# Transformer block: dilated attention, spatial gating unit and gated feed-forward network

A Trainium2 kernel in Tile, and a series of changes to it. Each change is traced through the code, then its result is given.

The 2048 tokens are handled as `NM = 4` blocks of 512; every fp32 matmul operand is split into a high and a low float32r part, and in the projections, gates and scores three products accumulate in PSUM. Projections run as Python generators built on `group`, which fills four `psd` banks and evacuates them through ScalarE and VectorE, while gates, transposes and scores share the two `qk` slots of `psq`. `_merge` interleaves two generators by step weights, so the projections of later blocks are traced between the steps of the attention `heads`. K, Q, V, weight splits and intermediate results pass through DRAM scratch tiles such as `kT`, `qT`, `vD` and `wc`. Semaphores follow from the order in which the code writes and reads each tile, and a tile waits for a slot of its tag until an earlier holder has had its last access.

## The inputs

The reference program's inputs, by name, type and shape:

~~~text
x: float32 [1, 2048, 1024]
positions: int32 [1, 2048]
pre_mix_norm: float32 [1, 1024]
w_in: float32 [1, 1024, 2560]
sgu_ln_gain: float32 [1, 512]
sgu_ln_bias: float32 [1, 512]
sgu_w_spatial: float32 [1, 8, 128, 128]
sgu_b_spatial: float32 [1, 8, 128]
attn_out_norm: float32 [1, 512]
sgu_out_norm: float32 [1, 512]
w_out: float32 [1, 1024, 1024]
post_mix_norm: float32 [1, 1024]
pre_ffn_norm: float32 [1, 1024]
w_gate: float32 [1, 1024, 2816]
w_up: float32 [1, 1024, 2816]
w_down: float32 [1, 2816, 1024]
post_ffn_norm: float32 [1, 1024]
~~~

## The kernel

This version passes the check below. Parts that the changes do not touch are left out, as marked.

~~~python
from contextlib import ExitStack
from itertools import islice
import numpy as np
import concourse.bass as bass
import concourse.tile as tile
from concourse import mybir
from concourse.masks import make_identity
F32 = mybir.dt.float32
F32R = mybir.dt.float32r
I32 = mybir.dt.int32
AF = mybir.ActivationFunctionType
ALU = mybir.AluOpType
PSUM = bass.MemoryType.PSUM
DRAM = bass.MemoryType.DRAM
P = 128
SEQ = 2048
DM = 1024
NM = 4
TB = 512
NH = 8
HD = 64
DFF = 2816
NFF = DFF // P
KT = DM // P
NEG = -1.0e30
RMS_EPS = 1e-6
LN_EPS = 1e-5
PI = float(np.float32(3.1415925))
def _two_pi_parts(bits, n):
    rest, parts = 2.0 * np.pi, []
    for _ in range(n):
        e = np.floor(np.log2(rest))
        q = 2.0 ** (e - bits + 1)
        part = np.floor(rest / q) * q
        parts.append(float(part))
        rest -= part
    return parts + [float(np.float32(rest))]
def shape_constants():
    i = np.arange(P)
    d = i[None, :] - i[:, None]
    ln2 = 8.0 * np.log(2.0)
    def logmul(dl):
        m = ((dl >= 0) & (dl <= 128)).astype(int) + ((dl >= 0) & (dl % 4 == 0)).astype(int)
        return np.where(m == 0, NEG, np.where(m == 1, 0.0, ln2))
    m0, m1, m2 = (logmul(d + 128 * k) for k in range(3))
    q = np.arange(256)
    r, nq, ii = q // 64, (q // 32) % 2, q % 32
    dt = nq[None, :] * 128 + 4 * ii[None, :] + r[None, :] - i[:, None]
    p1 = np.where((dt >= 0) & (dt <= 128), 0.0, NEG)
    tril = (i[None, :] <= i[:, None]).astype(np.float64)
    freq = np.float32(500000.0) ** (-np.arange(0, 16, 2, dtype=np.float32) / np.float32(16))
    fcol = np.repeat(freq, 16)[:, None]
    return np.ascontiguousarray(
        np.concatenate([m2, m2, m1, m2, m0, m0, m1, p1, tril, fcol], axis=1).astype(np.float32))
W_RAW = 4
HP_W = 1000
HP_E = 1000
HP_Q = 200
HP_O = 100
HP_P = -20
LATE_TAIL = 4
WARM = 24
W_KEPT = 4
HOLD = 15
SU_AT = 1
XR = 2
PV_LAG = 1
GATE_LAG = 1
PV_BUF = 3
R1 = 1.2
R2 = 1.1
W_SPL = 4
C_S4A = 0
C_S4B = 512
C_P1 = 896
C_TRIL = 1152
C_FREQ = 1280
C_W = 1281
class Body:
    def __init__(self, tc, ctx, t):
        self.tc, self.nc, self.ctx, self.t = tc, tc.nc, ctx, t
        self.const = ctx.enter_context(tc.tile_pool(name="const", bufs=1))
        self.dram = ctx.enter_context(tc.tile_pool(name="scr", bufs=1, space=DRAM))
        self.psd = ctx.enter_context(tc.tile_pool(name="psd", bufs=4, space=PSUM))
        self.psq = ctx.enter_context(tc.tile_pool(name="psq", bufs=2, space=PSUM))
        self.psv = ctx.enter_context(tc.tile_pool(name="psv", bufs=2, space=PSUM))
        self.wp = ctx.enter_context(tc.tile_pool(name="wp", bufs=1))
        self.tiny = ctx.enter_context(tc.tile_pool(name="tiny", bufs=1))
        d = self.dram
        self.kT = [[d.tile([512, TB], F32, name=f"kT{m}_{s}") for s in range(2)] for m in range(NM)]
        self.qT = [[d.tile([512, TB], F32, name=f"qT{m}_{s}") for s in range(2)] for m in range(NM)]
        self.vD = [d.tile([NH, TB, P], F32, name=f"vD{m}") for m in range(NM)]
        self.wc = [[[d.tile([P, 512], F32, name=f"wc{c}_{k}_{s}") for s in range(2)] for k in range(KT)]
                   for c in range(5)]
        self.seen = [False] * 5
        self.h = [None] * NM
        self.su = {}
        self.r0 = [None] * NM
        self.r1 = [None] * NM
        self.fD = [d.tile([NFF, P, TB], F32, name=f"fD{m}") for m in range(NM)]
        self.aT = [d.tile([4, P, TB], F32, name=f"aT{m}") for m in range(NM)]
        self.sT = [d.tile([4, P, TB], F32, name=f"sT{m}") for m in range(NM)]
        self.x1 = [d.tile([TB, DM], F32, name=f"x1_{m}") for m in range(NM)]
        self.rA = [d.tile([2 * TB], F32, name=f"rA{x}") for x in range(2)]
    def dma(self, out, in_):
        if out.dtype == F32R:
            out = out.bitcast(F32)
        if in_.dtype == F32R:
            in_ = in_.bitcast(F32)
        self.nc.sync.dma_start(out, in_)
    def rstd(self, ss, n, inv_n, eps, name, parts=P):
        v = self.nc.vector
        a = self.tiny.tile([parts, n], F32, name=name + "_a", tag="rs_a", bufs=3, padded_shape=[P, 32])
        y = self.tiny.tile([parts, n], F32, name=name + "_y", tag="rs_y", bufs=6, padded_shape=[P, 32])
        w = self.tiny.tile([parts, n], F32, name=name + "_w", tag="rs_w", bufs=3, padded_shape=[P, 32])
        v.tensor_scalar(a, ss, inv_n, eps, ALU.mult, ALU.add)
        v.tensor_scalar(y.bitcast(I32), a.bitcast(I32), 1, None, ALU.logical_shift_right)
        v.tensor_scalar(y.bitcast(I32), y.bitcast(I32), -1, 0x5F3759DF, ALU.mult, ALU.add)
        for _ in range(3):
            v.scalar_tensor_tensor(w, y, -0.5, y, ALU.mult, ALU.mult)
            v.tensor_tensor(w, w, a, ALU.mult)
            v.scalar_tensor_tensor(y, w, 1.5, y, ALU.add, ALU.mult)
        return y
    def wtile(self, src, perm=False, shape=None, save=None, pool=None, bufs=None):
        nc = self.nc
        pool, bufs = (pool, bufs) if pool else (self.wp, W_SPL)
        raw = self.wp.tile([P, 512], F32, name="w_raw", tag="w_raw", bufs=W_RAW)
        hi = pool.tile([P, 512], F32R, name="w_hi", tag="w_hi", bufs=bufs)
        lo = pool.tile([P, 512], F32R, name="w_lo", tag="w_lo", bufs=bufs)
        dst = raw if shape is None else raw.rearrange("p (a b) -> p a b", a=shape)
        self.dma(dst, src)
        if perm:
            rv = raw.rearrange("p (h a d) -> p a h d", h=8, a=8)
            hv = hi.rearrange("p (a h d) -> p a h d", h=8, a=8)
            lv = lo.rearrange("p (a h d) -> p a h d", h=8, a=8)
        else:
            rv, hv, lv = raw, hi, lo
        with self.tc.high_priority(HP_W):
            nc.scalar.copy(hv, rv)
            nc.vector.tensor_tensor(lv, rv, hv.bitcast(F32), ALU.subtract)
        if save is not None:
            self.dma(save[0], hi)
            self.dma(save[1], lo)
        return hi, lo
    def wcached(self, saved):
        nc = self.nc
        hi = self.wp.tile([P, 512], F32R, name="w_hi", tag="w_hi", bufs=W_SPL)
        lo = self.wp.tile([P, 512], F32R, name="w_lo", tag="w_lo", bufs=W_SPL)
        self.dma(hi, saved[0])
        self.dma(lo, saved[1])
        return hi, lo
    def group(self, nk, load, mms, evac, tail=2):
        nc = self.nc
        banks = [self.psd.tile([P, 512], F32, name="d", tag="d") for _ in range(4)]
        def emit(k, w, b):
            ops = mms(k, w, b)
            for j, (lhsT, rhs) in enumerate(ops):
                nc.tensor.matmul(banks[b], lhsT, rhs, start=(k == 0 and j == 0),
                                 stop=(k == nk - 1 and j == len(ops) - 1))
        for k in range(nk - tail):
            w = load(k)
            for b in range(4):
                emit(k, w, b)
            yield
        ws = [load(k) for k in range(nk - tail, nk)]
        for b in range(4):
            for k in range(nk - tail, nk):
                emit(k, ws[k - nk + tail], b)
            with self.tc.high_priority(HP_E):
                evac(b, banks[b])
            yield
    def setup(self, pool):
        nc = self.nc
        c = self.const
        self.ident = c.tile([P, P], F32, name="ident")
        make_identity(nc, self.ident)
        self.su_pool = pool
    def setup_gains(self):
        nc, t, c, pool = self.nc, self.t, self.const, self.su_pool
        self.gT = c.tile([P, 40], F32, name="gT")
        gl = pool.tile([40, P], F32, name="gl")
        for off, name, n in ((0, "pre_mix_norm", 8), (8, "attn_out_norm", 4), (12, "sgu_out_norm", 4),
                             (16, "pre_ffn_norm", 8)):
            self.dma(gl[off:off + n], t[name].rearrange("o (k p) -> (o k) p", p=P))
        self.dma(gl[24:32], t["sgu_b_spatial"][0])
        ps = self.psq.tile([P, 512], F32, name="qk", tag="qk")
        nc.tensor.transpose(ps[:, 0:32], gl[0:32], self.ident[0:32, 0:32])
        nc.scalar.copy(self.gT[:, 0:32], ps[:, 0:32])
    def consts(self, pool):
        self.cst = self.const.tile([P, C_TRIL], F32, name="cst")
        self.cs0 = pool.tile([P, C_W - C_TRIL], F32, name="cs0")
        self.dma(self.cs0, self.t["consts"][:, C_TRIL:C_W])
    def trig(self, pool):
        nc, t, v = self.nc, self.t, self.nc.vector
        pi = pool.tile([P, P], I32, name="pos_i")
        for i in range(8):
            self.dma(pi[16 * i:16 * i + 16], t["positions"].rearrange("o (g t) -> (o g) t", t=P))
        a = pool.tile([P, P], F32, name="ang")
        k = pool.tile([P, P], F32, name="ang_k")
        v.tensor_copy(a, pi)
        v.tensor_scalar(a, a, self.cs0[:, C_FREQ - C_TRIL:C_FREQ - C_TRIL + 1], None, ALU.mult)
        magic = 12582912.0
        for scale, nparts in ((2048.0, 4), (1.0, 3)):
            v.tensor_scalar(k, a, float(1.0 / (2 * np.pi * scale)), magic, ALU.mult, ALU.add)
            v.tensor_scalar(k, k, -magic, None, ALU.add)
            for part in _two_pi_parts(7, nparts):
                v.scalar_tensor_tensor(a, k, -part * scale, a, ALU.mult, ALU.add)
        v.tensor_scalar(a, a, PI, -PI, ALU.min, ALU.max)
        nc.scalar.activation(k, a, AF.Abs)
        v.tensor_scalar(k, k, -1.0, float(np.pi / 2), ALU.mult, ALU.add)
        s = pool.tile([P, P], F32, name="sin_t")
        c = pool.tile([P, P], F32, name="cos_t")
        nc.scalar.activation(s, a, AF.Sin)
        nc.scalar.activation(c, k, AF.Sin)
        self.cosD = self.dram.tile([8, SEQ], F32, name="cosD")
        self.sinD = self.dram.tile([8, SEQ], F32, name="sinD")
        for src, dst in ((s, self.sinD), (c, self.cosD)):
            self.dma(dst.rearrange("i (g t) -> (i g) t", t=P), src)
    def spatial(self, pool):
        nc = self.nc
        w = pool.tile([P, 8, P], F32, name="wsp")
# ... lines 222 to 224 left out
        wsh = pool.tile([P, 8, P], F32R, name="wsh")
        wsl = pool.tile([P, 8, P], F32R, name="wsl")
        for half in range(2):
            ps = self.psq.tile([P, 512], F32, name="qk", tag="qk")
# ... lines 229 to 234 left out
        self.wsD = self.dram.tile([P, 2, 8, P], F32, name="wsD")
        self.dma(self.wsD[:, 0], wsh)
        self.dma(self.wsD[:, 1], wsl)
    def prep(self, src, pool, tag, gcol, hi, lo, r=None, first=False):
        nc = self.nc
        def load(n):
            xs[n] = pool.tile([P, 4, 512], F32, name="xs", tag=tag[0], bufs=tag[1])
            for j in range(4):
                self.dma(xs[n][:, j, :], src[j * P:(j + 1) * P, 512 * n:512 * n + 512])
                yield
        xs = [None, None]
        if r is None:
            ss = self.tiny.tile([P, 2, 4], F32, name="ss", tag="ss", bufs=4)
            if first:
                drain(load(0), load(1))
                self.setup_gains()
            for n in range(2):
# ... lines 252 to 255 left out
            if first:
                ps = self.psq.tile([P, 512], F32, name="qk", tag="qk")
# ... lines 258 to 261 left out
        for n in range(2):
# ... lines 263 to 266 left out
            for kt in range(4 * n, 4 * n + 4):
                ps = self.psq.tile([P, 512], F32, name="qk", tag="qk")
# ... lines 269 to 275 left out
    def stats(self, m, pool):
        nc = self.nc
        ss = self.tiny.tile([P, 2, 4], F32, name="ss", tag="ss", bufs=4)
        for n in range(2):
            for j in range(4):
                xr = pool.tile([P, 512], F32, name="xst", tag="xst", bufs=2)
                self.dma(xr, self.t["x"][0, m * TB + j * P:m * TB + (j + 1) * P, 512 * n:512 * n + 512])
                nc.scalar.activation(self.junk, xr, AF.Square, accum_out=ss[:, n, j:j + 1])
                yield
        nc.vector.tensor_tensor(ss[:, 0, :], ss[:, 0, :], ss[:, 1, :], ALU.add)
        r = self.rstd(ss[:, 0, :], 4, 1.0 / DM, RMS_EPS, "nr")
        self.r0[m] = self.tiny.tile([P, 4], F32, name="r0", tag="r0", bufs=2)
        nc.vector.tensor_copy(self.r0[m], r)
    def ip_load(self, c):
        first, self.seen[c] = not self.seen[c], True
        if not first:
            return lambda k: self.wcached(self.wc[c][k])
        w_in = self.t["w_in"][0].rearrange("(k p) c -> k p c", p=P)
        return lambda k: self.wtile(w_in[k, :, c * 512:(c + 1) * 512], save=self.wc[c][k])
    def ip_load2(self, c, pool):
        self.seen[c] = True
        w_in = self.t["w_in"][0].rearrange("(k p) c -> k p c", p=P)
        kept = {}
        def load(k):
            pb = (pool, W_KEPT) if k >= W_SPL else (None, None)
            kept[k] = self.wtile(w_in[k, :, c * 512:(c + 1) * 512], perm=c < 2, pool=pb[0], bufs=pb[1])
            return kept[k]
        def again(k):
            for i in range(2):
                self.dma(self.wc[c][k][i], kept[k][i])
            return kept.pop(k)
        return load, again
    def ip_tiles(self, m, pool):
        self.h[m] = [[pool.tile([P, TB], F32R, name=n, tag=n, bufs=KT) for _ in range(KT)] for n in ("hh", "hl")]
        return self.h[m]
    def ip_start(self, m, pool, first=False):
        hh, hl = self.ip_tiles(m, pool)
        yield from self.prep(self.t["x"][0, m * TB:(m + 1) * TB], self.ip, ("big", 4), 0, hh, hl, self.r0[m], first)
    def tok(self, m):
        hh, hl = self.h[m]
        def mms(k, w, b):
            s = slice(b * P, (b + 1) * P)
            return ((hh[k][:, s], w[0]), (hh[k][:, s], w[1]), (hl[k][:, s], w[0]))
        return mms
    def feat(self, m):
        hh, hl = self.h[m]
        def mms(k, w, b):
            s = slice(b * P, (b + 1) * P)
            return ((w[0][:, s], hh[k]), (w[0][:, s], hl[k]), (w[1][:, s], hh[k]))
        return mms
    def rotary(self, m, pool, tabs, n=1):
        rows = slice(m * TB, (m + 1) * TB)
        cs = pool.tile([P, TB], F32, name="cs", tag="cs", bufs=n)
        sn = pool.tile([P, TB], F32, name="sn", tag="sn", bufs=n)
        for half in range(2):
            for dst, src in ((cs, self.cosD), (sn, self.sinD)):
                self.dma(dst[64 * half:64 * half + 64], src[:, rows].unsqueeze(0).broadcast_to([8, 8, TB]))
        tabs[m] = cs, sn
    def ip_kq(self, m, sec, load, tabs):
        nc, pool, v = self.nc, self.ip, self.nc.vector
        scr = (self.qT, self.kT)[sec][m]
        def evac(b, ps):
            cs, sn = tabs[m]
            oh = pool.tile([P, TB], F32R, name="io", tag="io", bufs=4)
            ol = pool.tile([P, TB], F32R, name="io", tag="io", bufs=4)
            if sec == 0:
                ohv, olv, src = self.s4(oh), self.s4(ol), self.i4(ps)
            else:
                ohv, olv, src = oh, ol, ps
            if b == 0:
                u = pool.tile([P, TB], F32, name="rot", tag="io", bufs=4)
                w = pool.tile([P, TB], F32, name="rot", tag="io", bufs=4)
                v.scalar_tensor_tensor(u[0:64], ps[64:128], -1.0, sn[64:128], ALU.mult, ALU.mult)
                v.tensor_tensor(u[64:128], ps[0:64], sn[0:64], ALU.mult)
                v.tensor_tensor(w, ps, cs, ALU.mult)
                v.tensor_tensor(w, w, u, ALU.add)
                src = self.i4(w) if sec == 0 else w
            nc.scalar.copy(ohv, src)
            v.tensor_tensor(olv, src, ohv.bitcast(F32), ALU.subtract)
            self.dma(scr[0][b * P:(b + 1) * P, :], oh)
            self.dma(scr[1][b * P:(b + 1) * P, :], ol)
        yield from self.group(KT, load, self.feat(m), evac)
    def ip_v(self, m, load):
        nc, pool, v = self.nc, self.ip, self.nc.vector
        def evac(b, ps):
            pv = ps.rearrange("p (h e d) -> p h e d", h=4, e=2)
            for e in range(2):
                vo = pool.tile([P, 4, 2, HD], F32R, name="io", tag="io", bufs=4)
                nc.scalar.copy(vo[:, :, e, :], pv[:, :, e, :])
                v.tensor_tensor(vo[:, :, 1 - e, :], pv[:, :, e, :], vo[:, :, e, :].bitcast(F32), ALU.subtract)
                self.dma(self.vD[m][e::2, b * P:(b + 1) * P, :].rearrange("h p d -> p h d"),
                         vo.rearrange("p h s d -> p h (s d)"))
        yield from self.group(KT, load, self.tok(m), evac)
    def ip_qkv(self, m):
        tabs = {}
        self.rotary(m, self.ip, tabs)
        yield from self.ip_kq(m, 1, self.ip_load(1), tabs)
        yield from self.ip_kq(m, 0, self.ip_load(0), tabs)
        yield from self.ip_v(m, self.ip_load(2))
    def ip_s(self, m, load, big=None):
        nc, pool, v = self.nc, self.ip, self.nc.vector
        big, bufs = big or (pool, 4)
        lng = pool.tile([P, 512], F32, name="lng", tag="cs", bufs=1)
        lnb = pool.tile([P, 512], F32, name="lnb", tag="sn", bufs=1)
        self.dma(lng, self.t["sgu_ln_gain"][0].partition_broadcast(P))
        self.dma(lnb, self.t["sgu_ln_bias"][0].partition_broadcast(P))
        part = self.su[m] = {}
        vs = [None] * 4
        st = self.tiny.tile([P, 4, 3], F32, name="st", tag="st", bufs=2)
        def evac(b, ps):
            vs[b] = pool.tile([P, 512], F32, name="vs", tag="io", bufs=4)
            nc.scalar.activation(vs[b], ps, AF.Gelu, accum_out=st[:, b, 0:1])
            v.tensor_scalar(st[:, b, 1:2], st[:, b, 0:1], -1.0 / 512, None, ALU.mult)
            nc.scalar.activation(self.junk, vs[b], AF.Square, bias=st[:, b, 1:2], accum_out=st[:, b, 2:3])
            if b < 3:
                return
            r = self.rstd(st[:, :, 2], 4, 1.0 / 512, LN_EPS, "ln")
            vh, vl = (big.tile([P, 4, 512], F32R, name=n, tag="big", bufs=bufs) for n in ("vh", "vl"))
            part["vh"], part["vl"] = vh, vl
            for j in range(4):
                v.scalar_tensor_tensor(vs[j], vs[j], st[:, j, 1:2], lng, ALU.add, ALU.mult)
                v.scalar_tensor_tensor(vs[j], vs[j], r[:, j:j + 1], lnb, ALU.mult, ALU.add)
                nc.scalar.copy(vh[:, j, :], vs[j])
                v.tensor_tensor(vl[:, j, :], vs[j], vh[:, j, :].bitcast(F32), ALU.subtract)
        yield from self.group(KT, load, self.tok(m), evac)
    def ip_u(self, m, load):
        part = self.su[m]
        def evac(b, ps):
            if b == 0:
                part["ug"] = self.ip.tile([P, 4, 512], F32, name="ug", tag="big", bufs=4)
            self.nc.scalar.activation(part["ug"][:, b, :], ps, AF.Gelu)
        yield from self.group(KT, load, self.tok(m), evac)
    def ip_su(self, m):
        yield from self.ip_s(m, self.ip_load(4))
        yield from self.ip_u(m, self.ip_load(3))
    def ip_gate(self, m):
        nc, pool, v = self.nc, self.ip, self.nc.vector
        part = self.su.pop(m)
        vh, vl, ug = part["vh"], part["vl"], part["ug"]
        ws = pool.tile([P, 2, 8, P], F32R, name="ws", tag="big", bufs=4)
        self.dma(ws, self.wsD)
        for _ in range(GATE_LAG):
            yield
        for g2 in range(4):
            ps = self.psq.tile([P, 512], F32, name="qk", tag="qk")
            for gg in range(2):
                g = 2 * g2 + gg
                o = ps[:, gg * 256:(gg + 1) * 256]
                c = slice(g * 64, (g + 1) * 64)
                nc.tensor.matmul(o, ws[:, 0, g, :], vh[:, :, c], start=True, stop=False)
                nc.tensor.matmul(o, ws[:, 0, g, :], vl[:, :, c], start=False, stop=False)
                nc.tensor.matmul(o, ws[:, 1, g, :], vh[:, :, c], start=False, stop=True)
            for gg in range(2):
                g = 2 * g2 + gg
                uv = ug[:, :, g * 64:(g + 1) * 64]
                v.scalar_tensor_tensor(uv, ps[:, gg * 256:(gg + 1) * 256].rearrange("p (n c) -> p n c", n=4),
                                       self.gT[:, 24 + g:25 + g], uv, ALU.add, ALU.mult)
            yield
        ss = self.tiny.tile([P, 4], F32, name="ssg", tag="ssg", bufs=2)
        for j in range(4):
            nc.scalar.activation(self.junk, ug[:, j, :], AF.Square, accum_out=ss[:, j:j + 1])
        r = self.rstd(ss, 4, 1.0 / 512, RMS_EPS, "sg")
        for j in range(4):
            nc.scalar.activation(ug[:, j, :], ug[:, j, :], AF.Copy, scale=r[:, j:j + 1])
        for _ in range(GATE_LAG):
            yield
        for ft in range(4):
            ps = self.psq.tile([P, 512], F32, name="qk", tag="qk")
            for j in range(4):
                nc.tensor.transpose(ps[:, j * P:(j + 1) * P], ug[:, j, ft * P:(ft + 1) * P], self.ident)
            o = pool.tile([P, TB], F32, name="io", tag="io", bufs=4)
            nc.scalar.activation(o, ps, AF.Copy, scale=self.gT[:, 12 + ft:13 + ft])
            self.dma(self.sT[m][ft], o)
            yield
    @staticmethod
    def s4(ap):
        return ap.rearrange("p (r i) -> p i r", r=4)
    @staticmethod
    def i4(ap):
        return ap.rearrange("p (i r) -> p i r", r=4)
    def attn_pools(self, pool):
        self.ap = pool
    def stacks(self, x, h):
        nc, pool = self.nc, self.ap
        nkm = 2 * (x + 1)
        def rows(scr):
            return scr.rearrange("(a h d) t -> h a d t", a=8, h=8)[h]
        qs = pool.tile([P, 4, 2, P], F32R, name="qs", tag="qs", bufs=1)
        ql = pool.tile([64, 4, 2, P], F32R, name="ql", tag="ql", bufs=1)
        ks = [pool.tile([P, TB], F32R, name="ks", tag="ks", bufs=4) for _ in range(nkm)]
# ... lines 466 to 473 left out
    def values(self, x, h):
        pool = self.ap
        nkm = 2 * (x + 1)
        v4 = [pool.tile([P, 4, P], F32R, name="v4", tag="v4", bufs=4) for _ in range(nkm)]
        n0 = 0 if x == 0 else 7
        v1t = pool.tile([P, 8 * (x + 1) - n0, P], F32R, name="v1", tag="v1", bufs=1, padded_shape=[P, 9, P])
# ... lines 480 to 488 left out
    def lanes(self, acc, op, name):
        nc, v = self.nc, self.nc.vector
        red = self.tiny.tile([P, 32], F32, name=name + "_r", tag="ln_r", bufs=2)
        oth = self.tiny.tile([P, 32], F32, name=name + "_o", tag="ln_o", bufs=2)
        tr = self.ap.tile([P, 1024], F32, name=name + "_t", tag="mt", bufs=1)
        v.transpose(tr, acc)
        v.tensor_reduce(red, tr.rearrange("p (b j) -> p b j", j=32), mybir.AxisListType.X, op)
        for n in (64, 32):
            v.tensor_copy(oth[0:n], red[n:2 * n])
            v.tensor_tensor(red[0:n], red[0:n], oth[0:n], op)
        return red
    def to_row(self, src, dst, name):
        t = self.tiny.tile([32, 32], F32, name=name + "_w", tag="ln_w", bufs=2)
        self.nc.vector.transpose(t, src)
        self.dma(dst.rearrange("(b a) -> b a", a=32), t)
    @staticmethod
    def qview(u, a):
        if u[1][0] == "s":
            o = u[1][1] * 256 + u[1][2] * 128
            return a[:, o:o + u[2]]
        return a.rearrange("p (r c) -> p r c", r=4)[:, :, 32 * u[1][1]:32 * u[1][2]]
    @staticmethod
    def uview(u, a, off):
        s = a[:, off:off + u[2]]
        return s if u[1][0] == "s" else s.rearrange("p (r c) -> p r c", r=4)
    @staticmethod
    def twins(us):
        return len(us) == 2 and us[0][2] == us[1][2] == 256
# ... lines 517 to 530 left out
    def scores(self, x, h, st):
# ... lines 532 to 538 left out
        def keys4(r, m):
            return lambda lo, hi: ks[m][lo:hi, r::4]
        def keys1(n):
            return lambda lo, hi: ks[n // 4][lo:hi, (n % 4) * P:(n % 4) * P + P]
# ... lines 543 to 564 left out
        def wide(us, u):
            return len(us) == 2 and us[0][2] == 256 and u[2] == 128
        macc = pool.tile([P, 1024], F32, name="macc", tag="acc", bufs=2)
        S = []
        seen = set()
        for us, cm in tiles:
            ps = self.psq.tile([P, 512], F32, name="qk", tag="qk")
# ... lines 572 to 589 left out
            s = pool.tile([P, 512], F32, name="S", tag="S", bufs=self.sbufs)
# ... lines 591 to 610 left out
    def mix(self, x, h, st, pair):
# ... lines 612 to 614 left out
        mb = pool.tile([P, 1024], F32, name="mb", tag="mt", bufs=1)
# ... lines 616 to 619 left out
        dacc = pool.tile([P, 1024], F32, name="dacc", tag="acc", bufs=2)
        yield
        A, B = (slice(0, 64), slice(64, 128)) if h % 2 == 0 else (slice(64, 128), slice(0, 64))
        a1 = pool.tile([P, 1024], F32, name="a1", tag="a1", bufs=1)
        if h % 2 == 0:
            pair["at"] = pool.tile([P, 1024], F32, name="at", tag="at", bufs=1)
            pair["un"] = pool.tile([P, 1024], F32, name="un2", tag="un2", bufs=1)
            pair["rb"] = pool.tile([P, 1024], F32, name="rb", tag="rb", bufs=1)
# ... lines 628 to 630 left out
        for phase in range(2):
            sel = [(us, s) for (us, cm), s in zip(tiles, S) if (cm is None) == (phase == 1)]
            banks = [self.psv.tile([P, 512], F32, name="pv", tag="pv") for _ in range(2)]
# ... lines 634 to 670 left out
            for us, s in sel:
# ... lines 672 to 680 left out
                ph = pool.tile([P, 512], F32R, name="ph", tag="ph", bufs=PV_BUF)
                pl = pool.tile([P, 512], F32R, name="pl", tag="pl", bufs=PV_BUF)
# ... lines 683 to 711 left out
        dd = self.dram.tile([1024], F32, name=f"dd{x}_{h}")
# ... lines 713 to 727 left out
    def attn_norm(self, x):
        red = self.lanes(self.ssq[x], ALU.add, "an")
        r = self.rstd(red[0:32], 32, 1.0 / 512, RMS_EPS, "an", parts=32)
        self.to_row(r, self.rA[x], "an")
        yield
    def ff_pools(self, pool, fpool):
        self.fp = pool
        self.fpool = fpool
    def out_rows(self, m, n_k, load, ops, res, gain, dst, keep, late=False):
        nc, v, pool = self.nc, self.nc.vector, self.fp
        y = [pool.tile([P, 4, 512], F32, name="y", tag="y", bufs=2) for _ in range(2)]
        ss = self.tiny.tile([P, 2, 4], F32, name="ssy", tag="ssy", bufs=3)
        grow = []
        for n in range(2):
            g = pool.tile([P, 512], F32, name="grow", tag="grow", bufs=1)
            self.dma(g, self.t[gain][0, 512 * n:512 * n + 512].partition_broadcast(P))
            grow.append(g)
        if keep:
            sk = self.tiny.tile([P, 2, 4], F32, name="ssk", tag="ssk", bufs=3)
        xs = {}
        todo = [(n, j) for j in range(4) for n in range(2)] if late else [(n, j) for n in range(2) for j in range(4)]
        def fetch(i):
            if i < 8:
                n, j = todo[i]
                tag, bufs = ("ah", KT) if late else ("xr", XR)
                xs[i] = pool.tile([P, 512], F32, name="xr", tag=tag, bufs=bufs)
                self.dma(xs[i], res[j * P:(j + 1) * P, 512 * n:512 * n + 512])
        def row(i, r):
            n, j = todo[i]
            yj = y[n][:, j, :]
            v.scalar_tensor_tensor(yj, yj, r, xs[i], ALU.mult, ALU.add)
            self.dma(dst[j * P:(j + 1) * P, 512 * n:512 * n + 512], yj)
            if keep:
                nc.scalar.activation(self.junk, yj, AF.Square, accum_out=sk[:, n, j:j + 1])
            if not late:
                fetch(i + XR)
# ... lines 764 to 767 left out
            def evac(b, ps, n=n):
                nc.scalar.activation(self.junk, ps, AF.Square, accum_out=ss[:, n, b:b + 1])
                v.tensor_tensor(y[n][:, b, :], ps, grow[n], ALU.mult)
                if late and n == 1:
                    v.tensor_tensor(ss[:, 0, b:b + 1], ss[:, 0, b:b + 1], ss[:, 1, b:b + 1], ALU.add)
                    r = self.rstd(ss[:, 0, b:b + 1], 1, 1.0 / DM, RMS_EPS, "po")
                    row(2 * b, r)
                    row(2 * b + 1, r)
# ... lines 776 to 783 left out
        if keep:
            v.tensor_tensor(sk[:, 0, :], sk[:, 0, :], sk[:, 1, :], ALU.add)
            r1 = self.rstd(sk[:, 0, :], 4, 1.0 / DM, RMS_EPS, "pk")
            self.r1[m] = self.tiny.tile([P, 4], F32, name="r1", tag="r1", bufs=NM)
            v.tensor_copy(self.r1[m], r1)
        yield
    def ffn_mid(self, m, nxt):
        if nxt is None:
            yield from self.ffn_down(m)
        else:
            yield from _merge(self.ffn_down(m), 49, self.ffn_prep(nxt), 12)
    def out_proj(self, m):
        nc, t, v, pool = self.nc, self.t, self.nc.vector, self.fp
        ah = [pool.tile([P, TB], F32R, name="ah", tag="ah", bufs=KT) for _ in range(KT)]
        al = [pool.tile([P, TB], F32R, name="al", tag="al", bufs=KT) for _ in range(KT)]
        rb = pool.tile([P, TB], F32, name="rbw", tag="tmp", bufs=4)
        order = [4, 5, 6, 7, 0, 1, 2, 3]
        with self.tc.high_priority(HP_O):
            for kt in order:
                raw = pool.tile([P, TB], F32, name="araw", tag="tmp", bufs=4)
                if kt < 4:
                    if kt == 0:
                        self.dma(rb, self.rA[m // 2][(m % 2) * TB:(m % 2 + 1) * TB].partition_broadcast(P))
                    self.dma(raw, self.aT[m][kt])
                    v.tensor_tensor(raw, raw, rb, ALU.mult)
                    g = self.gT[:, 8 + kt:9 + kt]
                    nc.scalar.activation(ah[kt], raw, AF.Copy, scale=g)
                    v.scalar_tensor_tensor(al[kt], raw, g, ah[kt].bitcast(F32), ALU.mult, ALU.subtract)
                else:
                    self.dma(raw, self.sT[m][kt - 4])
                    nc.scalar.copy(ah[kt], raw)
                    v.tensor_tensor(al[kt], raw, ah[kt].bitcast(F32), ALU.subtract)
        w_out = t["w_out"][0].rearrange("(k p) c -> k p c", p=P)
        def ops(k, w, b):
            s = slice(b * P, (b + 1) * P)
            k = order[k]
            return ((ah[k][:, s], w[0]), (ah[k][:, s], w[1]), (al[k][:, s], w[0]))
        rows = slice(m * TB, (m + 1) * TB)
        yield from self.out_rows(m, KT, lambda k, n: self.wtile(w_out[order[k], :, 512 * n:512 * n + 512]), ops,
                                 t["x"][0, rows], "post_mix_norm", self.x1[m], True)
    def ffn_prep(self, m):
        pool = self.fp
        ah = [pool.tile([P, TB], F32R, name="ah", tag="ah", bufs=KT) for _ in range(KT)]
        al = [pool.tile([P, TB], F32R, name="al", tag="al", bufs=KT) for _ in range(KT)]
        self.act = ah, al
        yield from self.prep(self.x1[m], pool, ("xs", 1), 16, ah, al, self.r1[m])
    def ffn_up(self, m):
        nc, t, v, pool = self.nc, self.t, self.nc.vector, self.fp
        ah, al = self.act
        wg = t["w_gate"][0].rearrange("(k p) c -> p k c", p=P)
        wu = t["w_up"][0].rearrange("(k p) c -> p k c", p=P)
        self.f = [None] * NFF, [None] * NFF
        for g in range(NFF // 2):
            cols = slice(256 * g, 256 * g + 256)
            def load(k):
                ks = slice(2 * k, 2 * k + 2)
                return (self.wtile(wg[:, ks, cols], shape=2), self.wtile(wu[:, ks, cols], shape=2))
            def feat(k, w, b):
                wh, wl = w[b // 2]
                out = []
                for kk in range(2):
                    s = slice(256 * kk + 128 * (b % 2), 256 * kk + 128 * (b % 2) + 128)
                    kt = 2 * k + kk
                    out += [(wh[:, s], ah[kt]), (wh[:, s], al[kt]), (wl[:, s], ah[kt])]
                return out
            hold = {}
            def evac(b, ps, g=g, hold=hold):
                if b < 2:
                    s = pool.tile([P, TB], F32, name="sil", tag="tmp", bufs=4)
                    nc.scalar.activation(s, ps, AF.Silu)
                    hold[b] = s
                else:
                    s = hold[b - 2]
                    v.tensor_tensor(s, ps, s, ALU.mult)
                    ff = 2 * g + b % 2
                    if self.fpool is not None:
                        self.fsplit(ff, s, self.fpool, NFF)
                    else:
                        self.dma(self.fD[m][ff], s)
            yield from self.group(KT // 2, load, feat, evac, tail=1)
    def fsplit(self, ff, s, pool, nb):
        fh, fl = self.f
        fh[ff] = pool.tile([P, TB], F32R, name="fh", tag="fh", bufs=nb)
        fl[ff] = pool.tile([P, TB], F32R, name="fl", tag="fl", bufs=nb)
        self.nc.scalar.copy(fh[ff], s)
        self.nc.vector.tensor_tensor(fl[ff], s, fh[ff].bitcast(F32), ALU.subtract)
    def ffn_down(self, m):
        t, pool = self.t, self.fp
        wd = t["w_down"][0].rearrange("(k p) c -> k p c", p=P)
        fh, fl = self.f
        spill = self.fpool is None
        def load_d(k, n):
            if spill:
                s = pool.tile([P, TB], F32, name="araw", tag="tmp", bufs=4)
                self.dma(s, self.fD[m][k])
                self.fsplit(k, s, pool, 2)
            return self.wtile(wd[k, :, 512 * n:512 * n + 512]) + (fh[k], fl[k])
        def ops(k, w, b):
            s = slice(b * P, (b + 1) * P)
            return ((w[2][:, s], w[0]), (w[2][:, s], w[1]), (w[3][:, s], w[0]))
        rows = slice(m * TB, (m + 1) * TB)
        yield from self.out_rows(m, NFF, load_d, ops, self.x1[m], "post_ffn_norm", t["out"][0, rows], False,
                                 m == NM - 1)
def _merge(a, na, b, nb):
    ia = ib = 0
    live = {0: a, 1: b}
    while live:
        if 1 not in live or (0 in live and ia * nb <= ib * na):
            w = 0
        else:
            w = 1
        try:
            next(live[w])
        except StopIteration:
            del live[w]
        if w == 0:
            ia += 1
        else:
            ib += 1
        yield
def drain(*gens):
    for g in gens:
        for _ in g:
            pass
def chain(*gens):
    for g in gens:
        yield from g
def call(f, *a):
    f(*a)
    yield
def merge(a, na, b, nb):
    drain(_merge(a, na, b, nb))
def build(tc, t):
    G = 8 + 2 * GATE_LAG
    with ExitStack() as ctx:
        b = Body(tc, ctx, t)
        b.junk = b.const.tile([P, 512], mybir.dt.bfloat16, name="junk")
        ipx = ExitStack()
        ip = ipx.enter_context(tc.tile_pool(name="ip", bufs=1, side="left"))
        b.ip = ip
        with tc.tile_pool(name="sp", bufs=1, side="right") as sp:
            with tc.tile_pool(name="su", bufs=1) as su:
                b.setup(su)
                drain(b.ip_start(0, sp, True))
                b.consts(sp)
                b.trig(su)
                w = [b.ip_load2(c, sp) for c in range(2)]
                tabs = {}
                g = b.ip_kq(0, 1, w[1][0], tabs)
                for _ in range(SU_AT):
                    next(g)
                p = b.ip_start(1, ip)
                drain(_merge(g, 10 - SU_AT, chain(islice(p, 8), call(b.rotary, 0, sp, tabs, 2), p), 17))
            with tc.tile_pool(name="su2", bufs=1) as su:
                b.spatial(su)
            b.rotary(1, sp, tabs, 2)
            b.dma(b.cst, t["consts"][:, 0:C_TRIL])
            drain(_merge(chain(b.ip_kq(1, 1, w[1][1], tabs), *(b.ip_kq(m, 0, w[0][m], tabs) for m in range(2)),
                               b.ip_v(0, b.ip_load(2)), b.ip_su(0)), 60,
                         chain(b.stats(2, sp), b.stats(3, sp)), 16))
        atx = ExitStack()
        at = atx.enter_context(tc.tile_pool(name="at", bufs=1, side="right"))
        b.attn_pools(at)
        b.sbufs = 12
        ssq = at.tile([P, 1024], F32, name="ssq")
        b.ssq = [ssq, ssq]
        def heads(x):
            st, pair = {}, {}
            yield from b.scores(x, 0, st)
            if x == 0:
                for _ in range(HOLD):
                    yield
            for h in range(NH):
                ahead = b.scores(x, h + 1, st) if h + 1 < NH else iter(())
                for step in b.mix(x, h, st, pair):
                    yield
                    if step:
                        next(ahead, None)
                        yield
                for _ in ahead:
                    yield
            yield from b.attn_norm(x)
        g1 = b.ip_gate(1)
        w1 = chain(_merge(b.ip_v(1, b.ip_load(2)), 10, b.ip_gate(0), G), b.ip_su(1),
                   islice(g1, GATE_LAG + 4), _merge(b.ip_start(2, ip), 16, g1, GATE_LAG + 4), b.ip_su(2),
                   _merge(b.ip_qkv(2), 30, b.ip_gate(2), 2 * G), b.ip_start(3, ip), b.ip_su(3),
                   _merge(b.ip_qkv(3), 30, b.ip_gate(3), 2 * G))
        merge(w1, 130 + 24 + 4 * G, heads(0), 175 * R1 + HOLD)
        ipx.close()
        ffx = ExitStack()
        ff = ffx.enter_context(tc.tile_pool(name="ff", bufs=1, side="left"))
        b.ff_pools(ff, None)
        merge(chain(b.out_proj(0), b.out_proj(1), b.ffn_prep(0), b.ffn_up(0), b.ffn_mid(0, 1), b.ffn_up(1),
                    b.ffn_mid(1, None)), 294 + 24, heads(1), (8 * 29 + 1) * R2)
        atx.close()
        ff2 = ctx.enter_context(tc.tile_pool(name="ff2", bufs=1, side="right"))
        drain(b.out_proj(2), b.out_proj(3), b.ffn_prep(2))
        b.ff_pools(ff, ff2)
        drain(b.ffn_up(2), b.ffn_mid(2, 3), b.ffn_up(3), b.ffn_mid(3, None))
        ffx.close()
_INS = ["x", "positions", "pre_mix_norm", "w_in", "sgu_ln_gain", "sgu_ln_bias", "sgu_w_spatial", "sgu_b_spatial",
        "attn_out_norm", "sgu_out_norm", "w_out", "post_mix_norm", "pre_ffn_norm", "w_gate", "w_up", "w_down",
        "post_ffn_norm"]
def kernel(**inputs):
    import concourse.bacc as _bacc
    from concourse.bass_utils import run_bass_kernel_spmd as _run
    nc = _bacc.Bacc("TRN2", target_bir_lowering=False, num_devices=1)
    arrays, args = {}, {}
    for name in _INS:
        a = np.ascontiguousarray(inputs[name])
        arrays[f"in_{name}"] = a
        args[name] = nc.dram_tensor(f"in_{name}", a.shape, mybir.dt.from_np(a.dtype), kind="ExternalInput").ap()
    c = shape_constants()
    arrays["consts"] = c
    args["consts"] = nc.dram_tensor("consts", c.shape, F32, kind="ExternalInput").ap()
    args["out"] = nc.dram_tensor("out", (1, SEQ, DM), F32, kind="ExternalOutput").ap()
    with tile.TileContext(nc) as tc:
        build(tc, args)
    r = _run(nc, [arrays], core_ids=[0])
    return r.results[0]["out"]
~~~

## The check

Each version is built for the chip and then run in the instruction-level simulator with its race detector on. The run must end, and the outputs must be finite and agree with the reference within bounds. A version can fail by a data race (a PSUM bank conflict among them), a semaphore race, a deadlock, NaN or inf, wrong values, a read of memory that it has not written, or a refusal by the build. The simulator fills memory that was never written with NaN and refuses most reads of bytes that still belong to an earlier tile. Tile gives a tile its slot at its first write; tiles of one tag take their slots in the order in which the code first writes them, while other ready work may be reordered; a deadlock over slots is found when the kernel is built.

## Change 1, to the kernel above

~~~diff
--- before.py
+++ after.py
@@ -927,7 +927,7 @@
                 drain(b.ip_start(0, sp, True))
                 b.consts(sp)
                 b.trig(su)
-                w = [b.ip_load2(c, sp) for c in range(2)]
+                w = [b.ip_load2(c, sp) for c in range(5)]
                 tabs = {}
                 g = b.ip_kq(0, 1, w[1][0], tabs)
                 for _ in range(SU_AT):
~~~

The list `w` now holds `ip_load2` loader pairs for all five column sections of `w_in` in place of the first two, while the calls that take weights stay as they are. Two things are to be checked: whether every `wc` tile that `wcached` reads has been written by then, and whether the `w_hi` and `w_lo` slots in `wp` that `kept` holds are released before later loads need them.

`ip_load2` executes `self.seen[c] = True` as soon as it is called, before any weight moves. With `range(5)` all five flags are True, yet only `w[0]` and `w[1]` are handed to `ip_kq`. `wc` has two writers: `save=self.wc[c][k]` in `ip_load`, reached when `first` is true, and the `again` closure of `ip_load2`.

`b.ip_v(0, b.ip_load(2))` now evaluates `first` as False and takes `return lambda k: self.wcached(self.wc[c][k])`. The `again` for c = 2 is `w[2][1]`, which nothing calls. The `load(0)` of `ip_v(0)` therefore issues `self.dma(hi, saved[0])` from `wc[2][0][0]`, a DRAM tile with no writer, so all 128 × 512 elements are unwritten. `ip_su(0)` would repeat this for sections 4 and 3, but it stands later in the chain.

The slots do not decide. The three extra loaders are never run and their `kept` stays empty; section 1 keeps k 0–3 in `wp` and k 4–7 in `sp`, and its last reader, `ip_kq(1, 1, w[1][1], tabs)`, precedes section 0's loads. The weights of section 2 arrive as NaN.

Verdict: it produces NaN or inf.

Result: the version produced NaN or inf.

~~~text
NonfiniteError: wc2_0_0_127 has 65536 nan elements, 100%
~~~

## Change 2, to the kernel above

~~~diff
--- before.py
+++ after.py
@@ -61,7 +61,6 @@
 LATE_TAIL = 4
 WARM = 24
 W_KEPT = 4
-HOLD = 15
 SU_AT = 1
 XR = 2
 PV_LAG = 1
@@ -927,7 +926,7 @@
                 drain(b.ip_start(0, sp, True))
                 b.consts(sp)
                 b.trig(su)
-                w = [b.ip_load2(c, sp) for c in range(2)]
+                w = [b.ip_load2(c, sp) for c in range(5)]
                 tabs = {}
                 g = b.ip_kq(0, 1, w[1][0], tabs)
                 for _ in range(SU_AT):
@@ -939,8 +938,13 @@
             b.rotary(1, sp, tabs, 2)
             b.dma(b.cst, t["consts"][:, 0:C_TRIL])
             drain(_merge(chain(b.ip_kq(1, 1, w[1][1], tabs), *(b.ip_kq(m, 0, w[0][m], tabs) for m in range(2)),
-                               b.ip_v(0, b.ip_load(2)), b.ip_su(0)), 60,
+                               *(b.ip_v(m, w[2][m]) for m in range(2)), b.ip_s(1, w[4][0]),
+                               b.ip_s(0, w[4][1], (sp, 2)), b.ip_u(1, w[3][0])), 80,
                          chain(b.stats(2, sp), b.stats(3, sp)), 16))
+            merge(b.ip_u(0, w[3][1]), 10, b.ip_gate(1), G)
+            g0 = b.ip_gate(0)
+            drain(islice(g0, GATE_LAG + 4))
+            drain(_merge(b.ip_start(2, ip), 16, g0, GATE_LAG + 4))
         atx = ExitStack()
         at = atx.enter_context(tc.tile_pool(name="at", bufs=1, side="right"))
         b.attn_pools(at)
@@ -950,9 +954,6 @@
         def heads(x):
             st, pair = {}, {}
             yield from b.scores(x, 0, st)
-            if x == 0:
-                for _ in range(HOLD):
-                    yield
             for h in range(NH):
                 ahead = b.scores(x, h + 1, st) if h + 1 < NH else iter(())
                 for step in b.mix(x, h, st, pair):
@@ -963,12 +964,9 @@
                 for _ in ahead:
                     yield
             yield from b.attn_norm(x)
-        g1 = b.ip_gate(1)
-        w1 = chain(_merge(b.ip_v(1, b.ip_load(2)), 10, b.ip_gate(0), G), b.ip_su(1),
-                   islice(g1, GATE_LAG + 4), _merge(b.ip_start(2, ip), 16, g1, GATE_LAG + 4), b.ip_su(2),
-                   _merge(b.ip_qkv(2), 30, b.ip_gate(2), 2 * G), b.ip_start(3, ip), b.ip_su(3),
+        w1 = chain(b.ip_su(2), _merge(b.ip_qkv(2), 30, b.ip_gate(2), 2 * G), b.ip_start(3, ip), b.ip_su(3),
                    _merge(b.ip_qkv(3), 30, b.ip_gate(3), 2 * G))
-        merge(w1, 130 + 24 + 4 * G, heads(0), 175 * R1 + HOLD)
+        merge(w1, 100 + 12 + 2 * G, heads(0), 175 * R1)
         ipx.close()
         ffx = ExitStack()
         ff = ffx.enter_context(tc.tile_pool(name="ff", bufs=1, side="left"))
~~~

Blocks 0 and 1 now finish their projections and gates, and block 2's `ip_start` runs, before the attention pool opens, with `ip_load2` serving all five sections and `HOLD` gone. Two things are to be checked: whether each tile of tag `big` in `ip` finds a slot freed by code before its first write, and whether every section's `kept` weights are released before the next section's loads need their slots.

`ip_s(1, ...)` puts `vh` and `vl` into `big` of `ip`, `ip_u(1, ...)` adds `ug`, and `ip_s(0, ...)` uses two slots of `sp`. In `merge(b.ip_u(0, w[3][1]), 10, b.ip_gate(1), G)` with G = 10 the steps alternate, so the gate's first step writes `ws` as fourth tile. Block 0's `ug` appears in step 7 of `ip_u(0)`, after six gate steps; steps 2–5 held every read of `vh`, `vl` and `ws`. Afterwards block 0's `ug` and `ws` plus two `xs` make four. Block 2 needs `vh`, `vl`, `ug`, `ws`: four again. Each wait points to code already traced.

Each section keeps k 0–3 in the four `wp` slots and k 4–7 in `W_KEPT` = 4 slots of `sp`. The order is sections 1, 0, 2, 4, 3, each `load` followed by its `again`, whose group ends before the next section's `load(0)`. Each `again` also fills its `wc`, so `ip_su(2)` reads written weights.

Both `ip_v` calls drain before `heads(0)` starts, and no use of `HOLD` remains.

Verdict: it passes the check.

Result: the version passed the check.

## Change 3, to the kernel above

~~~diff
--- before.py
+++ after.py
@@ -963,12 +963,11 @@
                 for _ in ahead:
                     yield
             yield from b.attn_norm(x)
-        g1 = b.ip_gate(1)
         w1 = chain(_merge(b.ip_v(1, b.ip_load(2)), 10, b.ip_gate(0), G), b.ip_su(1),
-                   islice(g1, GATE_LAG + 4), _merge(b.ip_start(2, ip), 16, g1, GATE_LAG + 4), b.ip_su(2),
+                   _merge(b.ip_start(2, ip), 16, b.ip_gate(1), G), b.ip_su(2),
                    _merge(b.ip_qkv(2), 30, b.ip_gate(2), 2 * G), b.ip_start(3, ip), b.ip_su(3),
                    _merge(b.ip_qkv(3), 30, b.ip_gate(3), 2 * G))
-        merge(w1, 130 + 24 + 4 * G, heads(0), 175 * R1 + HOLD)
+        merge(w1, 130 + 24 + 4 * G, heads(0), 175 * R1)
         ipx.close()
         ffx = ExitStack()
         ff = ffx.enter_context(tc.tile_pool(name="ff", bufs=1, side="left"))
~~~

`ip_gate(1)` is now merged whole with `ip_start(2, ip)` instead of being advanced first, and `HOLD` leaves the weight of `heads(0)`. Two things are to be checked: whether `ws` gets its `big` slot without waiting on work queued behind the gate's own `qk` tiles, and whether `ip_v(1)` writes `vD[1]` before `values` in `heads(0)` reads it.

After `ip_su(1)`, block 1's `vh`, `vl` and `ug` hold three of the four `big` slots. `_merge(b.ip_start(2, ip), 16, b.ip_gate(1), G)` with G = 10 runs `ip_start` first, and its `load` writes `xs[0]` into the fourth slot. The gate's first step then asks for `ws`, a fifth tile. After one more `ip_start` step the gate's second step writes its first `qk` tile with `ws[:, 0, g, :]`.

Now the circle. `ws` needs one of four slots. `vh` and `vl` are given back after the gate's matmuls, which read `ws`; `ug` after the gate's transposes, later still. `xs[0]` is given back after `prep`'s `kt` loop, whose `qk` tiles follow the gate's, since two steps cannot cover the four yields of `load`. Tiles of `qk` are first written in code order, so they stand behind a matmul that waits for `ws`. The `qk` tiles of `heads(0)` queue there too.

The second place holds: `ip_v(1)` ends at `w1` step 19, preceded by 20 `heads` steps, against 21 with the weight 225. The circle alone stops the build.

Verdict: it deadlocks.

Result: the version deadlocked.

~~~text
DeadlockException: Deadlock detected!
Tile qs_3244 (needed by I-3248, InstDMACopy from kernel.py::110) is waiting for a slot of tag 'qs' (without tag= or offset=, a tile's tag is its name) of pool 'at' (bufs=1); all of that tag's slots are held by qs_2855.
Tile ql_3245 (needed by I-3250, InstDMACopy from kernel.py::110) is waiting for a slot of tag 'ql' (without tag= or offset=, a tile's tag is its name) of pool 'at' (bufs=1); all of that tag's slots are held by ql_2856.
Tile ws_2853 (needed by I-2854, InstDMACopy from kernel.py::110) is waiting for a slot of tag 'big' of pool 'ip' (bufs=4); all of that tag's slots are held by ug_2743, vh_2523, vl_2524, xs_2837.
[cut]
~~~
